# A change to a kernel

A Trainium2 kernel in Tile for eight cores. Each change is traced through the code before it is run; then its result is given, and at the end why.

## The inputs

From the reference program:

~~~python
D_MODEL = 1024
BATCH = 1
SEQ = 1024
DEPTH = 2
GRID_W = 64
CTX_LEN = 256
N_MIXERS = 2
D_RNN = 1024
RG_HEADS = 8
RG_BLOCK = D_RNN // RG_HEADS
RG_CONV = 4
RG_C = 8.0
POOL_WINDOWS = (2, 4, 8, 16)
N_POOL_GROUPS = len(POOL_WINDOWS)
POOL_GROUP = D_MODEL // N_POOL_GROUPS
D_FF = 3 * D_MODEL
FFN_CONV = 3
N_MOD = 6
N_RG_LAYERS = (DEPTH + 1) // 2
N_POOL_LAYERS = DEPTH // 2
EPS = 1e-6
kernel_name = "hybrid_rglru_pool_dit_trunk"
_drawn_inputs = setup_float32
def setup_float32(seed: int = 0) -> dict:
    key = jax.random.key(0)
    ks = iter(jax.random.split(key, 32))
    f32 = jnp.float32
    def nrm(shape, scale):
        return jax.random.normal(next(ks), shape, f32) * scale
    a0 = jax.random.uniform(next(ks), (N_RG_LAYERS, 2, D_RNN), f32, 0.9, 0.999)
    return {
        "x": nrm((BATCH, SEQ, D_MODEL), 1.0),
        "c": nrm((BATCH, D_MODEL), 1.0),
        "ctx": nrm((BATCH, CTX_LEN, D_MODEL), 1.0),
        "c_ctx": nrm((D_MODEL,), 1.0),
        "ada_w": nrm((DEPTH, D_MODEL, N_MOD * D_MODEL), 0.5 * D_MODEL ** -0.5),
        "ada_b": nrm((DEPTH, N_MOD * D_MODEL), 0.01),
        "norm_pre_mix": 1.0 + nrm((DEPTH, D_MODEL), 0.05),
        "norm_post_mix": 1.0 + nrm((DEPTH, D_MODEL), 0.05),
        "norm_pre_ffn": 1.0 + nrm((DEPTH, D_MODEL), 0.05),
        "norm_post_ffn": 1.0 + nrm((DEPTH, D_MODEL), 0.05),
        "rg_w_in": nrm((N_RG_LAYERS, D_MODEL, 2 * D_RNN), D_MODEL ** -0.5),
        "rg_conv_w": nrm((N_RG_LAYERS, RG_CONV, D_RNN), RG_CONV ** -0.5),
        "rg_conv_b": nrm((N_RG_LAYERS, D_RNN), 0.01),
        "rg_gate_a_w": nrm((N_RG_LAYERS, 2, RG_HEADS, RG_BLOCK, RG_BLOCK), RG_BLOCK ** -0.5),
        "rg_gate_a_b": nrm((N_RG_LAYERS, 2, D_RNN), 0.01),
        "rg_gate_x_w": nrm((N_RG_LAYERS, 2, RG_HEADS, RG_BLOCK, RG_BLOCK), RG_BLOCK ** -0.5),
        "rg_gate_x_b": nrm((N_RG_LAYERS, 2, D_RNN), 0.01),
        "rg_lambda": jnp.log(a0) - jnp.log1p(-a0),
        "rg_w_out": nrm((N_RG_LAYERS, D_RNN, D_MODEL), D_RNN ** -0.5),
        "pool_w": nrm((N_POOL_LAYERS, N_POOL_GROUPS, POOL_GROUP, POOL_GROUP), POOL_GROUP ** -0.5),
        "pool_b": nrm((N_POOL_LAYERS, D_MODEL), 0.01),
        "pool_scale": 1.0 + nrm((N_POOL_LAYERS, D_MODEL), 0.1),
        "ffn_w_up": nrm((DEPTH, D_MODEL, 2 * D_FF), D_MODEL ** -0.5),
        "ffn_conv_w": nrm((DEPTH, FFN_CONV, D_FF), FFN_CONV ** -0.5),
        "ffn_conv_b": nrm((DEPTH, D_FF), 0.01),
        "ffn_w_down": nrm((DEPTH, D_FF, D_MODEL), D_FF ** -0.5),
    }
def setup_float32(seed=0):
    import zlib
    import numpy as np
    out = dict(_drawn_inputs(seed))
    spreads = {}
    factors = {'ctx': 4.244,
     'norm_post_mix': 2.679,
     'norm_post_ffn': 2.917,
     'rg_conv_b': 6.093,
     'rg_gate_a_b': 39.289,
     'rg_gate_x_b': 23.543,
     'pool_b': 8.0,
     'ffn_conv_b': 8.0}
    for name, (base, spread) in spreads.items():
        noise = np.random.default_rng([zlib.crc32(name.encode()), seed]).standard_normal(out[name].shape)
        drawn = base * np.exp(spread * noise) if base else spread * noise
        out[name] = __import__('jax').numpy.asarray(drawn.astype(out[name].dtype))
    for name, factor in factors.items():
        out[name] = (out[name] * factor).astype(out[name].dtype)
    return out
def setup_inputs():
    return {k: jnp.asarray(v).astype(jnp.bfloat16) for k, v in setup_float32(0).items()}
~~~

## The kernel

This version passes the check below. Parts that the changes do not touch are left out, as marked.

~~~python
import numpy as np
import concourse.bass as bass
import concourse.tile as tile
from concourse import mybir
from concourse.libnrt import PhysicalAddress, get_dma_mask_from_physical, logical_to_physical_core_id
F32 = mybir.dt.float32
BF = mybir.dt.bfloat16
A = mybir.ActivationFunctionType
OP = mybir.AluOpType
ET = mybir.EngineType
GROUPS = [list(range(8))]
EPS = 1e-6
LNEXP = "natural_log_exp_and_others"
S8 = ("core_a", "core_b", "hbm")
CUT = ((0, 24), (24, 72), (72, 128))
WINDOWS = (2, 4, 8, 16)
PIECE = ((0, 80), (80, 128))
LEAD = 128 - CUT[1][1] - 2
RUN = LEAD + CUT[0][1] - 1
def input_shard_spec():
    return {
        "x": (None, S8, None),
# ... lines 23 to 40 left out
        def band(n):
            t = np.arange(n)
            lo, hi = np.clip(t - w // 2, 0, n), np.clip(t + w // 2, 0, n)
            s = np.arange(n)[:, None]
            return ((s >= lo[None]) & (s < hi[None])).astype(np.float32), (hi - lo).astype(np.float32)
# ... lines 46 to 57 left out
    ins = {k: t[tuple(slice(None) for _ in t.shape)] for k, t in ins.items()}
# ... lines 59 to 68 left out
def body(tc, nc, ins, out, tabs, pid, P):
    v, act, pe, gp, sp = nc.vector, nc.scalar, nc.tensor, nc.gpsimd, nc.sync
    def after(d, on):
        tc.add_manual_dep(
            d.ins, on.ins.name,
            mybir.DependencyInfo(mybir.DependencyClass.Sync, mybir.DependencyReason.DATA),
            reason="order")
        return d
    def pt(shape, dt, name, **kw):
        return P.tile(shape, dt, name=name, **kw)
    class Exchange:
        def __init__(self, outs_):
            self.outs = outs_
            self.cm = tc.collective(replica_groups=GROUPS, shared_outs=outs_, sems=len(outs_))
        def __enter__(self):
            self.cc = self.cm.__enter__()
            return self
        def __exit__(self, *a):
            return self.cm.__exit__(*a)
        def send(self, i, mine, **kw):
            n = self.cc.remote_dma_broadcast_einops(self.outs[i], mine, remote_sem=self.cc.sems[i], **kw)
            self.cc.wait_inc(self.cc.sems[i], n, acquire=[self.outs[i]])
    GATHER = dict(repeat="R p f -> S p R f")
# ... lines 92 to 110 left out
    def carve(o, shape):
        n = int(np.prod(shape[1:]))
        t = arenaC[:, o:o + n]
        return t.rearrange("p (k n) -> p k n", k=shape[1]) if len(shape) == 3 else t
    winr = carve(0, [128, 8, 128])
    wing = carve(1024, [128, 8, 128])
    wlr = carve(2048, [128, 8, 128])
    wlg = carve(3072, [128, 8, 128])
    wc = carve(4096, [128, 8, 128])
    gw = pt([128, 4, 128], BF, "gw")
    gp.dma_start(out=ra_[16:112, :], in_=ins["ada_b"].rearrange("l (a b) -> (l a) b", b=128))
    gp.dma_start(out=ra_[0:16, :], in_=ins["norm_pre_mix"].rearrange("l (a b) -> (l a) b", b=128))
    sp.dma_start(out=x_in[:], in_=ins["x"][0])
    sp.dma_start(out=r0[0:1, :], in_=ins["c"])
    sp.dma_start(out=r0[1:2, :], in_=ins["c_ctx"].rearrange("(a b) -> a b", a=1))
    sp.dma_start(out=adaA, in_=ins["ada_w"][0, :, 0:2048])
    sp.dma_start(out=winr, in_=wiv[:, :, bass.ds(pid * 128 + 1024, 128)])
    sp.dma_start(out=ctx_in, in_=ins["ctx"][0])
# ... lines 129 to 134 left out
        sp.dma_start(out=rs_[o:o + n, :], in_=src)
    gp.memset(ident[:], 0.0)
    gp.affine_select(out=ident[:], in_=ident[:], compare_op=OP.not_equal, fill=1.0, base=0,
                     pattern=[[-1, 128]], channel_multiplier=1)
# ... lines 139 to 146 left out
    parS = pt([128, 11], F32, "parS")
# ... lines 148 to 152 left out
    xT = [pt([128, 8, b - a], BF, f"xT{c}") for c, (a, b) in enumerate(CUT)]
    xall = [pt([128, 8, 8, b - a], BF, f"xall{c}", tag=f"xall{c}") for c, (a, b) in enumerate(CUT)]
    resT = pt([128, 8, 128], BF, "resT")
    x1T = pt([128, 8, 128], BF, "x1T")
    x1 = pt([128, 1024], BF, "x1")
    x2 = None
# ... lines 159 to 163 left out
    mod1 = pt([128, 48], F32, "mod1")
    def small(name, n=1, p=128):
        return pt([p, n], F32, name)
    def by_core(t, c):
        return t.rearrange("p (r t) -> p r t", r=8)[:, :, CUT[c][0]:CUT[c][1]]
    def cols(ps, c):
        return ps[:, 0:8 * (CUT[c][1] - CUT[c][0])]
    def cols_r(ps, c):
        return cols(ps, c).rearrange("p (r i) -> p r i", r=8)
    def halves(t):
        return [t[:, 0:512], t[:, 512:1024]]
    def adab(l, o, n):
        return parA[:, 16 + 48 * l + o:16 + 48 * l + o + n]
    def mcols(l, j):
        return mod0[:, 8 * j:8 * j + 8, 0] if l == 0 else mod1[:, 8 * j:8 * j + 8]
    def pool_rstd(parts, n, name):
        m = small(name + "_m", p=n)
        v.tensor_scalar(m[:], parts[0], parts[1], EPS, OP.add, OP.add)
        r = small(name + "_r", p=n)
        gp.tensor_tensor(r[:], m[:], mhalf[0:n, :], OP.pow)
        return r
    def prefetch(func):
        act.activation(junk[:], epsc[:], func)
    def warm(n, ps, on=None):
        for i in range(n):
            m = pe.matmul(ps[:, 0:512], lhsT=ones_s[:], rhs=wz[:], start=True, stop=True)
            if i == 0 and on is not None:
                after(m, on)
    def make_row(name, gate, gain, eng):
        gc = small(name + "_c", 8)
        eng.tensor_tensor(gc[:], gate, gain, OP.mult)
        hi = pt([128, 8], BF, name + "_hi")
        eng.tensor_copy(hi[:], gc[:])
        lo = small(name + "_lo", 8)
        eng.tensor_tensor(lo[:], gc[:], hi[:], OP.subtract)
        d = pt([128, 2, 8, 128], BF, name + "_d", tag="rowdiag")
        for i, t in enumerate((hi, lo)):
            eng.tensor_tensor(d[:, i], ident[:].unsqueeze(1).to_broadcast([128, 8, 128]),
                              t[:].unsqueeze(2).to_broadcast([128, 8, 128]), OP.mult)
        row = pt([128, 1024], F32, name)
        ps = {}
        def spread(h, ps_of):
            ps[h] = ps_of(f"{name}_p{h}")
            for i in range(2):
                pe.matmul(ps[h][:], lhsT=ones_s[:], rhs=d[:, i, 4 * h:4 * h + 4, :], start=(i == 0), stop=(i == 1))
        def finish(h):
            act.copy(row[:, 512 * h:512 * h + 512], ps[h][:])
        return row, spread, finish
    def load_up(l, gate):
        wv = ins["ffn_w_up"][l].rearrange("(k p) n -> p k n", p=128)
        for j in range(2):
            for q in range(2):
                d = sp.dma_start(out=wup[l][:, 4 * q:4 * q + 4, 384 * j:384 * j + 384],
                                 in_=wv[:, 4 * q:4 * q + 4, bass.ds(pid * 384 + 3072 * j, 384)])
                after(d, gate)
    def down_pieces(l):
# ... lines 220 to 222 left out
        def load(n, gate):
            for _ in range(min(n, len(todo))):
                m, q = todo.pop(0)
                after(sp.dma_start(out=ts[m][:, 2 * q:2 * q + 2, :], in_=wv[m][:, 2 * q:2 * q + 2, :]), gate)
        return ts, load
    def shift_col(l):
        sh = pt([128, 8], BF, f"shf{l}")
        gp.tensor_copy(sh[:], mcols(l, 3))
        return sh
    def up_bias(l, sh, ps):
        for m in range(6):
            for k in range(8):
                pe.matmul(ps[:, m:m + 1], lhsT=wup[l][:, k, 128 * m:128 * m + 128], rhs=sh[:, k:k + 1],
                          start=(k == 0), stop=(k == 7))
        b = small(f"upb{l}", 6)
        return b, lambda eng: (eng.copy if eng is act else eng.tensor_copy)(b[:], ps[:, 0:6])
    def up_fold(l):
        af = small(f"af{l}", 8)
        v.scalar_tensor_tensor(af[:], mcols(l, 4), 1.0, parB[:, 16 + 8 * l:24 + 8 * l], OP.add, OP.mult)
        def fold(ks, eng):
            for k in ks:
                w = wup[l][:, k, :]
                if eng is act:
                    act.activation(w, w, A.Copy, scale=af[:, k:k + 1])
                else:
                    v.tensor_scalar(w, w, af[:, k:k + 1], None, OP.mult)
        return fold
    with tc.sbuf_pool(name="rg", bufs=1) as B, tc.psum_pool(name="smps", bufs=2) as SM:
        def bt(shape, dt, name, **kw):
            return B.tile(shape, dt, name=name, **kw)
        def sm(shape, dt, name):
            return SM.tile(shape, dt, name=name, tag="sm")
        flat = lambda t: t[:].rearrange("p r k i -> p r (k i)")
        gA = bt([128, 8, 32], F32, "gA")
        call = bt([128, 8, 8, 32], BF, "call")
        ex = Exchange([gA[:]] + [flat(xall[c]) for c in range(3)] + [flat(call)])
        ex.__enter__()
        p0 = sm([128, 2], BF, "p0")
        pe.transpose(p0[:], r0[:], ident[0:2, 0:2])
        th0 = bt([128, 2], F32, "th0")
        s0 = [small(f"x0s{h}") for h in range(2)]
        act.activation(sq[:], x_in[:, 0:512], A.Square, scale=1.0 / 32.0, accum_out=s0[0][:])
        sqd = bt([128, 512], BF, "sqd")
        v.scalar_tensor_tensor(sqd[:], x_in[:, 512:1024], 1.0 / 1024.0, x_in[:, 512:1024], OP.mult, OP.mult,
                               accum_out=s0[1][:])
        act.activation(th0[:], p0[:], A.Tanh, scale=0.5)
        prefetch(A.Softplus)
        rx = pool_rstd([s0[0][:], s0[1][:]], 128, "x0")
        th1 = bt([128, 2], F32, "th1")
        v.tensor_scalar(th1[:], th0[:], 0.5, 0.5, OP.mult, OP.add)
        v.tensor_tensor(sil[:], th1[:], p0[:], OP.mult)
        zpool = tc.psum_pool(name="zps", bufs=1)
        Z = zpool.__enter__()
        def zt(name, n=512):
            return Z.tile([128, 512], F32, name=name)[:, 0:n]
        for h in range(2):
            v.tensor_scalar(halves(xhat)[h], halves(x_in)[h], rx[:], None, OP.mult)
        wps = zt("wps")
        warm(3, wps)
        mps = sm([128, 16, 2], F32, "mpsA")
        for i in range(16):
            pe.matmul(mps[:, i, :], lhsT=adaA[:, 128 * i:128 * i + 128], rhs=sil[:], start=True, stop=True)
        mA = bt([128, 32], F32, "mA")
        v.tensor_copy(mA[:], mps[:].rearrange("p i s -> p (i s)"))
        xp = sm([128, 8, 128], BF, "xp")
        for fb in range(8):
            pe.transpose(xp[:, fb, :], xhat[:, 128 * fb:128 * fb + 128], ident[:])
        for c in (0, 2, 1):
            v.tensor_copy(xT[c][:], xp[:, :, slice(*CUT[c])])
        for c in (None, 0, 2, 1):
            if c is None:
                ex.send(0, mA[:], **GATHER)
                continue
            ex.send(1 + c, xT[c][:].rearrange("p k i -> p (k i)"), **GATHER)
        sc0 = [small(f"c0s{h}", p=32) for h in range(2)]
        for h in range(2):
            act.activation((sq, sqb)[h][0:32, :], ctx_in[:, 512 * h:512 * h + 512], A.Square, scale=1.0 / 32.0,
                           accum_out=sc0[h][:])
        p1 = sm([128, 112], BF, "p1")
        pe.transpose(p1[:], ra_[:], ident[0:112, 0:112])
        warm(2, wps)
        p1s = sm([128, 11], BF, "p1s")
        pe.transpose(p1s[:], rs_[:], ident[0:11, 0:11])
        warm(3, wps)
        rl = bt([128, 9 * 128 + 4], BF, "rl")
        rc = bt([128, 259], BF, "rc")
        mAs = bt([128, 32], F32, "mAs")
        v.reduce_sum(mAs[:], gA[:].rearrange("p r f -> p f r"), axis=mybir.AxisListType.X)
        v.tensor_copy(parA[:], p1[:])
        v.tensor_tensor(mod0[:, 0:16, :], mAs[:].rearrange("p (i s) -> p i s", s=2),
                        adab(0, 0, 16).unsqueeze(2).to_broadcast([128, 16, 2]), OP.add)
        acol = bt([128, 2, 8], F32, "acol")
        shb = bt([128, 2, 8], BF, "shb")
        v.scalar_tensor_tensor(acol[:, 0], mod0[:, 8:16, 0], 1.0, parA[:, 0:8], OP.add, OP.mult)
        for s in range(2):
            gp.tensor_copy(shb[:, s], mod0[:, 0:8, s])
        rcx = pool_rstd([sc0[0][:], sc0[1][:]], 32, "c0")
        for k in range(8):
            if k < 7:
                v.tensor_scalar(wlr[:, k, :], winr[:, k, :], acol[:, 0, k:k + 1], None, OP.mult)
            else:
                act.activation(wlr[:, k, :], winr[:, k, :], A.Copy, scale=acol[:, 0, k:k + 1])
        chat = arenaC[0:32, 5120:6144]
        act.activation(chat, ctx_in[:], A.Copy, scale=rcx[:])
        v.scalar_tensor_tensor(acol[:, 1], mod0[:, 8:16, 1], 1.0, parA[:, 0:8], OP.add, OP.mult)
        cps = sm([128, 8, 32], BF, "cps")
        cT = bt([128, 8, 32], BF, "cT")
        rec = {c: zt(f"rec{c}") for c in (0, 2, 1)}
        rlv = rl[:, LEAD + 2:LEAD + 1026]
        pb = sm([128, 4], F32, "pb")
        zb = bt([128, 4], F32, "zb")
        def z_mm(c):
            for k in range(8):
                z = pe.matmul(cols(rec[c], c), lhsT=wlr[:, k, :], rhs=xall[c][:, :, k, :],
                              start=(k == 0), stop=(k == 7))
            return z
        def z_out(c):
            act.activation(by_core(rlv, c), cols_r(rec[c], c), A.Identity, bias=zb[:, 0:1])
        for s in range(2):
            for k in range(8):
                pe.matmul(pb[:, s:s + 1], lhsT=winr[:, k, :], rhs=shb[:, s, k:k + 1], start=(k == 0), stop=(k == 7))
        v.tensor_copy(zb[:, 0:2], pb[:, 0:2])
        z = z_mm(0)
        for fb in range(8):
            pe.transpose(cps[:, fb, :], chat[:, 128 * fb:128 * fb + 128], ident[0:32, 0:32])
        for k in range(8):
            v.tensor_scalar(wc[:, k, :], winr[:, k, :], acol[:, 1, k:k + 1], None, OP.mult)
        v.tensor_copy(cT[:], cps[:])
        v.tensor_copy(parS[:], p1s[:])
        hb = bt([128, 4], F32, "hb")
        v.tensor_scalar(hb[:], parS[:, 5:9], 0.5, None, OP.mult)
        dg = bt([128, 4, 128], BF, "dg")
        for k in range(4):
            v.tensor_scalar(dg[:, k, :], ident[:], parS[:, k:k + 1], None, OP.mult)
        for t, a, b, n in ((rl, LEAD + 2, LEAD + 1026, 9 * 128 + 4), (rc, 2, 258, 259)):
            v.memset(t[:, 0:a], 0.0)
            v.memset(t[:, b:n], 0.0)
        cl = bt([128, 2], F32, "cl")
        cln = bt([128, 2], F32, "cln")
        ex.send(4, cT[:].rearrange("p k i -> p (k i)"), **GATHER)
        for d in range(2):
            for j, key in enumerate(("rg_gate_a_w", "rg_gate_x_w")):
                after(sp.dma_start(out=gw[:, 2 * d + j, :], in_=ins[key][0, d, 0]), z)
        z = z_mm(2)
        ex.__exit__(None, None, None)
        z_out(0)
        spl = bt([128, 2], F32, "spl")
        act.activation(spl[:], parS[:, 9:11], A.Softplus, scale=-1.0)
        prefetch(A.Tanh)
        z_out(2)
        after(sp.dma_start(out=wing, in_=wiv[:, :, bass.ds(pid * 128, 128)]), z)
        after(sp.dma_start(out=adaB, in_=ins["ada_w"][0, :, 2048:6144]), z)
        for o, n, src in (
                (0, 16, ins["norm_post_mix"].rearrange("l (a b) -> (l a) b", b=128)),
                (16, 16, ins["norm_pre_ffn"].rearrange("l (a b) -> (l a) b", b=128)),
                (32, 16, ins["norm_post_ffn"].rearrange("l (a b) -> (l a) b", b=128)),
                (48, 18, ins["ffn_conv_w"].rearrange("l k (m b) -> (l k m) b", b=128)),
                (66, 6, ins["ffn_conv_b"].rearrange("l (m b) -> (l m) b", b=128))):
            after(sp.dma_start(out=rb_[o:o + n, :], in_=src), z)
        load_up(0, z)
        ub = bt([128, 1536], BF, "ub")
        cb = parS[:, 4:5]
        def runs(t, at, last):
            w = t[:, at:at + 9 * 128].rearrange("p (j i) -> p j i", i=128)
            return w[:, 0:8, RUN:128] if last else w[:, :, 0:RUN]
        UB = 256 - LEAD
        sa = [bt([128, 1280], BF, f"sa{k}", tag=tg)[:, 0:5 * RUN].rearrange("p (j i) -> p j i", i=RUN)
              for k, tg in enumerate(("w0", "m0", "w1", "m1"))]
        VJ = 5
        def tap(k):
            return runs(rl, k, False)[:, 0:VJ]
        act.activation(sa[1], tap(1), A.Identity, scale=parS[:, 1:2], bias=cb)
        v.tensor_scalar(sa[0], tap(0), parS[:, 0:1], None, OP.mult)
        v.scalar_tensor_tensor(sa[2], tap(2), parS[:, 2:3], sa[0], OP.mult, OP.add)
        v.scalar_tensor_tensor(sa[3], tap(3), parS[:, 3:4], sa[2], OP.mult, OP.add)
        v.tensor_tensor(runs(ub, UB, False)[:, 0:VJ], sa[1], sa[3], OP.add)
        v.tensor_scalar(cl[:], spl[:], 4.0, None, OP.mult)
        v.tensor_scalar(cln[:], spl[:], -4.0, None, OP.mult)
        z_mm(1)
        cva = zt("cva", (9 - VJ) * RUN).rearrange("p (j i) -> p j i", i=RUN)
        for k in range(4):
            pe.matmul(cva, lhsT=dg[:, k, :], rhs=runs(rl, k, False)[:, VJ:9], start=(k == 0), stop=(k == 3))
        z_out(1)
        act.activation(runs(ub, UB, False)[:, VJ:9], cva, A.Identity, bias=cb)
        cvl = sm([128, 8, 128 - RUN], F32, "cvl")
        for k in range(4):
            pe.matmul(cvl[:], lhsT=dg[:, k, :], rhs=runs(rl, k, True), start=(k == 0), stop=(k == 3))
        v.tensor_scalar(runs(ub, UB, True), cvl[:], cb, None, OP.add)
        zpool.__exit__(None, None, None)
        gpool = tc.psum_pool(name="rgps", bufs=2, reuse_waits="tile")
        PS = gpool.__enter__()
        def gate_tile(d, which):
            return PS.tile([128, 1536], F32, name=f"gt{d}{which}", tag="big")
        def gate_runs(ps, d, last):
            o, i = runs(ps, 256 - 256 * d, last), runs(ub, UB, last)
            n = 8 if last else 9
            edges = [e for e in ((0, 2, 6, n) if d == 0 else (0, 4, 8, 9)) if e <= n]
            for a, b in zip(edges, edges[1:]):
                pe.matmul(o[:, a:b], lhsT=gw[:, 2 * d, :], rhs=i[:, a:b], start=True, stop=True)
        def gate_mm(d, which):
            ps = gate_tile(d, which)
            base = 0 if d == 0 else 256
            cuts = (LEAD, 512, 1024, LEAD + 1280)
            for a, b in zip(cuts, cuts[1:]):
                pe.matmul(ps[:, a:b], lhsT=gw[:, 2 * d + which, :], rhs=ub[:, base + a - LEAD:base + b - LEAD],
                          start=True, stop=True)
            return ps
        def gate_act(ps, d, which):
            th = bt([128, 1280], BF, f"th{d}{which}", tag=f"thi{d}")
            act.activation(th[:], ps[:, LEAD:LEAD + 1280], A.Tanh, scale=0.5, bias=hb[:, 2 * which + d:2 * which + d + 1])
            return th
        thf = [bt([128, 1408], F32, f"th{d}0", tag=f"thr{d}") for d in range(2)]
        def th_part(d, part):
            if part is None:
                at = LEAD + 1024 * d
                o, i = thf[d][:, at:at + 256], gtc[:, d]
            else:
                o, i = (runs(t, 256 - 256 * d, part) for t in (thf[d], gt[d]))
            act.activation(o, i, A.Tanh, scale=0.5, bias=hb[:, d:d + 1])
        gt = [gate_tile(d, 0) for d in range(2)]
        for d in range(2):
            gate_runs(gt[d], d, False)
            th_part(d, False)
        for d in range(2):
            gate_runs(gt[d], d, True)
            th_part(d, True)
        rec3 = sm([128, 256], F32, "rec3")
        for k in range(8):
            pe.matmul(rec3[:], lhsT=wc[:, k, :], rhs=call[:, :, k, :], start=(k == 0), stop=(k == 7))
        v.tensor_scalar(rc[:, 2:258], rec3[:], zb[:, 1:2], None, OP.add)
        cvc = sm([128, 256], F32, "cvc")
        for k in range(4):
            pe.matmul(cvc[:], lhsT=dg[:, k, :], rhs=rc[:, k:k + 256], start=(k == 0), stop=(k == 3))
        v.tensor_scalar(ub[:, 0:256], cvc[:], cb, None, OP.add)
        gp.tensor_copy(ub[:, 1280:1536], ub[:, 0:256])
        gtc = sm([128, 2, 256], F32, "gtc")
        for d in range(2):
            pe.matmul(gtc[:, d], lhsT=gw[:, 2 * d, :], rhs=ub[:, 0:256], start=True, stop=True)
        for d in range(2):
            th_part(d, None)
        def exp_a(d, thr):
            a = bt([128, 1280], F32, f"a{d}")
            act.activation(a[:], thr, A.Exp, scale=cln[:, d:d + 1], bias=cln[:, d:d + 1])
            return a
        def tanh_t(d, thr):
            t = bt([128, 1280], BF, f"t{d}")
            act.activation(t[:], thr, A.Tanh, scale=cl[:, d:d + 1], bias=cl[:, d:d + 1])
            return t
        def w_of(d, thi):
            w = bt([128, 1280], BF, f"w{d}", tag=f"w{d}")
            v.scalar_tensor_tensor(w[:], thi[:], 1.0, ub[:, 256 * d:256 * d + 1280], OP.add, OP.mult)
            return w
        def q_of(d, a, eng):
            q = bt([128, 1280], BF, f"q{d}")
            eng.tensor_tensor(q[:], a[:], a[:], OP.mult)
            return q
        def v_of(d, q, t):
            v.scalar_tensor_tensor(t[:], q[:], 1.0, t[:], OP.add, OP.mult)
            return t
        thr0, thr1 = (t[:, LEAD:LEAD + 1280] for t in thf)
# ... lines 483 to 490 left out
        for k in range(8):
            v.tensor_scalar(wlg[:, k, :], wing[:, k, :], acol[:, 0, k:k + 1], None, OP.mult)
        q0 = q_of(0, a0, v)
        q1 = q_of(1, a1, gp)
        w0 = w_of(0, thi0)
        v0 = v_of(0, q0, t0)
        w1 = w_of(1, thi1)
        v1 = v_of(1, q1, t1)
        pbg = sm([128, 1], F32, "pbg")
        for k in range(8):
            pe.matmul(pbg[:], lhsT=wing[:, k, :], rhs=shb[:, 0, k:k + 1], start=(k == 0), stop=(k == 7))
        v.tensor_copy(zb[:, 2:3], pbg[:])
        mB = bt([128, 32], F32, "mB")
        mpsB = sm([128, 32], F32, "mpsB")
        for i in range(32):
            zB = pe.matmul(mpsB[:, i:i + 1], lhsT=adaB[:, 128 * i:128 * i + 128], rhs=sil[:, 0:1], start=True, stop=True)
        v.tensor_copy(zb[:, 2:3], pbg[:])
        gB = bt([128, 8, 32], F32, "gB")
        gM1 = bt([128, 8, 48], F32, "gM1")
        ex = Exchange([gB[:], gM1[:], gya[0][:], gya[1][:]])
        ex.__enter__()
        act.copy(mB[:], mpsB[:])
        ex.send(0, mB[:], **GATHER)
        wov = ins["rg_w_out"][0].rearrange("(k p) n -> p k n", p=128)
        for q in range(2):
            after(sp.dma_start(out=ada1[:, 3072 * q:3072 * q + 3072], in_=ins["ada_w"][1, :, 3072 * q:3072 * q + 3072]), zB)
        gpt = PS.tile([128, 1536], F32, name="gps", tag="big")
        gps = [gpt[:, 512 * c:512 * c + 512] for c in range(3)]
        for c in range(3):
            for k in range(8):
                zg = pe.matmul(cols(gps[c], c), lhsT=wlg[:, k, :], rhs=xall[c][:, :, k, :], start=(k == 0), stop=(k == 7))
        for q in range(4):
            after(sp.dma_start(out=w_out[:, 2 * q:2 * q + 2, :], in_=wov[:, 2 * q:2 * q + 2, :]), zg)
        xrp = sm([128, 8, 128], BF, "xrp")
        for fb in range(8):
            pe.transpose(xrp[:, fb, :], x_in[:, 128 * fb:128 * fb + 128], ident[:])
        pB = sm([128, 72], BF, "pB")
        pe.transpose(pB[:], rb_[:], ident[0:72, 0:72])
        mm1 = bt([128, 48], F32, "mm1")
        mps1 = PS.tile([128, 512], F32, name="mps1", tag="big")
        for i in range(48):
            pe.matmul(mps1[:, i:i + 1], lhsT=ada1[:, 128 * i:128 * i + 128], rhs=sil[:, 0:1], start=True, stop=True)
        half = 640
        def mul_w(d, lo, hi, b, w, eng=v):
            eng.tensor_tensor(b[:, lo:hi], b[:, lo:hi], w[:, lo:hi], OP.mult)
        def scan_part(d, lo, hi, b, h, a, first):
            if d == 0:
                init = 0.0 if first else h[:, lo - 1:lo]
                return v.tensor_tensor_scan(h[:, lo:hi], a[:, lo:hi], b[:, lo:hi], init, OP.mult, OP.add)
            init = 0.0 if first else h[:, hi:hi + 1]
            s = slice(hi - 1, lo - 1 if lo else None, -1)
            return v.tensor_tensor_scan(h[:, s], a[:, s], b[:, s], init, OP.mult, OP.add)
        m0, m1 = (bt([128, 1280], BF, f"m{d}", tag=f"m{d}") for d in range(2))
        h0, h1 = (bt([128, 1280], BF, f"h{d}", tag=f"thr{d}") for d in range(2))
        act.activation(m0[:, 0:half], v0[:, 0:half], A.Sqrt, scale=0.25)
        act.activation(m1[:, half:1280], v1[:, half:1280], A.Sqrt, scale=0.25)
        act.activation(m0[:, half:1280], v0[:, half:1280], A.Sqrt, scale=0.25)
        act.activation(m1[:, 0:half], v1[:, 0:half], A.Sqrt, scale=0.25)
        act.copy(parB[:], pB[:])
        act.copy(mm1[:], mps1[:, 0:48])
        mul_w(0, 0, half, m0, w0)
        scan_part(0, 0, half, m0, h0, a0, True)
        def fold_sum(g, dst, bias):
            for n in (4, 2, 1):
                gp.tensor_tensor(g[:, 0:n], g[:, 0:n], g[:, n:2 * n], OP.add)
            gp.tensor_tensor(dst, g[:, 0], bias, OP.add)
        fold_sum(gB, mod0[:, 16:48, 0], adab(0, 16, 32))
        mul_w(1, half, 1280, m1, w1, gp)
        mul_w(0, half, 1280, m0, w0, gp)
        mul_w(1, 0, half, m1, w1, gp)
        scan1 = scan_part(1, half, 1280, m1, h1, a1, True)
        scan_part(0, half, 1280, m0, h0, a0, False)
        ex.send(1, mm1[:], **GATHER)
        gg = bt([128, 1024], BF, "gg")
        for c in range(3):
            act.activation(by_core(gg[:], c), cols_r(gps[c], c), A.Gelu_apprx_tanh, bias=zb[:, 2:3])
        act.copy(resT[:], xrp[:])
        wps = PS.tile([128, 1536], F32, name="wps2", tag="big")
        warm(3, wps, on=scan1)
        ubias0, upb0 = up_bias(0, shift_col(0), sm([128, 512], F32, "ub0"))
        upb0(act)
        warm(5, wps)
        lat = [t.rearrange("p (r t) -> p r t", r=8) for t in (h0[:, 256:1280], h1[:, 0:1024], gg[:])]
        def out_part(i, rs, eng):
            lo, hi = ((0, C0), (C0, 128))[i]
            f, b, g = (t[:, rs, lo:hi] for t in lat)
            eng.tensor_tensor(gy[i][:, rs], f, b, OP.add)
            eng.tensor_tensor(gy[i][:, rs], gy[i][:, rs], g, OP.mult)
        gy = [bt([128, 8, n], BF, f"gy{i}") for i, n in enumerate((C0, 128 - C0))]
        out_part(1, slice(5, 8), gp)
        scan_part(1, 0, half, m1, h1, a1, False)
        out_part(0, slice(0, 8), v)
        out_part(1, slice(0, 5), v)
        for i in range(2):
            ex.send(2 + i, gy[i][:].rearrange("p r t -> p (r t)"), **A2A)
        ex.__exit__(None, None, None)
        Gf, Gf_spread, Gf_done = make_row("Gf0", mcols(0, 5), parB[:, 32:40], gp)
        fold_sum(gM1, mod1[:], adab(1, 0, 48))
        sh1 = shift_col(1)
        act.preload_act_table_set(LNEXP)
        gm = small("gm0", 8)
        v.tensor_tensor(gm[:], mcols(0, 2), parB[:, 0:8], OP.mult)
        up_fold(0)(range(8), v)
        gpool.__exit__(None, None, None)
    with tc.sbuf_pool(name="ffn", bufs=1, reuse_waits="tile") as C, \
            tc.psum_pool(name="fps", bufs=1, reuse_waits="tile") as PS:
        def ct(shape, dt, name, **kw):
            return C.tile(shape, dt, name=name, **kw)
        def ps_up(name, shape=(128, 512), dt=F32):
            return PS.tile(list(shape), dt, name=name, tag="up", bufs=6)
        def ps_y(name, shape=(128, 512)):
            return [PS.tile(list(shape), F32, name=f"{name}{h}", tag="y", bufs=2) for h in range(2)]
        def stage_feat(name, mm, gcol, xres, xnew, ex, base, loads, side, fill, late):
# ... lines 604 to 606 left out
            t = [dict() for _ in range(3)]
            def tmp(key, h):
                t[h][key] = ct([128, 8, ns[h]], BF, f"{name}{key}{h}", tag=f"st{key}{h}")
                return t[h][key]
            def mms(h, fbs):
                if h not in y:
                    y[h] = (PS.tile([128, 8, ns[h]], F32, name=f"{name}y{h}", tag="y", bufs=2) if h < 2
                            else ps_up(f"{name}y2", (128, 8, ns[h])))
                for fb in fbs:
                    mm(y[h], fb, h)
            def mean(h, i, key):
                msp[h, i] = ps_up(f"{name}ms{h}{i}", (128, ns[h]))
                for fb in range(8):
                    pe.matmul(msp[h, i][:], lhsT=ones_s[:], rhs=t[h][key][:, fb, :], start=(fb == 0), stop=(fb == 7))
            def rs(h, i):
                l = ct([128, 64], F32, f"{name}l{h}{i}", tag=f"stl{h}{i}")[:, 0:ns[h]]
                act.activation(l, msp[h, i][:], A.Ln, bias=epsc[:], scale=1.0 / 1024.0 if i else 1.0)
                r = ct([128, 64], BF, f"{name}r{h}{i}", tag=f"str{h}{i}")[:, 0:ns[h]]
                act.activation(r, l, A.Exp, scale=-0.5)
                return r.unsqueeze(1).to_broadcast([128, 8, ns[h]])
            def square(h):
                act.activation(tmp("sa", h)[:], y[h][:], A.Square, scale=1.0 / 32.0)
            def square2(h):
                v.tensor_tensor(tmp("sb", h)[:], xnew[:, :, hs[h]], xnew[:, :, hs[h]], OP.mult)
            def gain(h):
                v.tensor_tensor(tmp("yg", h)[:], y[h][:], gcol[:].unsqueeze(2).to_broadcast([128, 8, ns[h]]), OP.mult)
            def combine(h, r):
                tt = tmp("t", h)
                v.tensor_tensor(tt[:], t[h]["yg"][:], r, OP.mult)
                v.tensor_tensor(xnew[:, :, hs[h]], tt[:], xres[:, :, hs[h]], OP.add)
            def send(h, r):
                i = v.tensor_tensor(xT[h][:], xnew[:, :, hs[h]], r, OP.mult)
                ex.send(base + h, xT[h][:].rearrange("p k i -> p (k i)"), **GATHER)
                return i
            mms(0, range(8))
# ... lines 642 to 672 left out
            def step0():
                mean(1, 1, "sb")
                send(1, rs(1, 1))
            def step1():
                mean(2, 0, "sa")
                combine(2, rs(2, 0))
                square2(2)
            def mix2():
                mms(2, range(8))
                gain(2)
                square(2)
            def last():
                mean(2, 1, "sb")
                send(2, rs(2, 1))
                ex.__exit__(None, None, None)
            return {0: step0, 1: mix2, 3: step1, 6: last} if side else {0: step0, 1: step1, 5: last}
        def to_tokens(src, dst, name):
            ps = ps_up(name, (128, 1024), BF)
            for fb in range(8):
                pe.transpose(ps[:, 128 * fb:128 * fb + 128], src[:, fb, :], ident[:])
            act.copy(dst[:], ps[:])
        def ffn(l, wd, load_wd, ubias, name, steps):
            wf = wup[l]
            ub = [ct([128, 1026], BF, f"{name}u{m}", tag=f"ub{m}") for m in range(3)]
# ... lines 697 to 700 left out
            def up(j, c, nload):
                ps = ps_up(f"{name}up{j}{c}")
                for k in range(8):
                    i = pe.matmul(cols(ps, c), lhsT=wf[:, k, 128 * j:128 * j + 128], rhs=xall[c][:, :, k, :],
                                  start=(k == 0), stop=(k == 7))
                load_wd(nload, i)
                return ps
            def evac(ps, j, c):
                dst = ub[j][:, 1:1025] if j < 3 else vb[j - 3][:]
                act.activation(by_core(dst, c), cols_r(ps, c), A.Identity, bias=ubias[:, j:j + 1])
            def cw(k, m):
                o = 48 + 9 * l + 3 * k + m
                return parB[:, o:o + 1]
# ... lines 714 to 725 left out
            def gelu(m, c1):
                g = ct([128, 1024], BF, f"{name}g{m}", tag="g", bufs=2)
                act.activation(g[:], c1[:], A.Gelu_apprx_tanh)
                gl[m] = g
            def glu(m, ex):
                a = ct([128, 1024], BF, f"{name}a{m}", tag="a", bufs=2)
                i = v.tensor_tensor(a[:], gl[m][:], vb[m][:], OP.mult)
                ex.send(m, a[:], **A2A)
                return i
            for i in range(12):
                c, j = divmod(i, 6)
                evac(up(j, c, (2, 2, 2, 1, 1, 1)[j] if c else 0), j, c)
                if i in steps:
                    steps[i]()
                if i == max(steps):
                    prefetch(A.Gelu_apprx_tanh)
            ps = [up(j, 2, 1) for j in range(6)]
            rv = [ct([128, 8, 128], BF, f"{name}ra{m}", tag=f"ra{m}") for m in range(3)]
            with Exchange([t[:] for t in rv]) as ex:
                evac(ps[0], 0, 2)
                c0 = conv(0)
                evac(ps[1], 1, 2)
                gelu(0, c0)
                c1 = conv(1)
                evac(ps[2], 2, 2)
                evac(ps[3], 3, 2)
                gelu(1, c1)
                glu(0, ex)
                c2 = conv(2)
                evac(ps[4], 4, 2)
                glu(1, ex)
                gelu(2, c2)
                evac(ps[5], 5, 2)
                act.preload_act_table_set(LNEXP)
                last = glu(2, ex)
            return rv, last
        def down_tok(rv, wd, y):
            for m in range(3):
                for t, (lo, hi) in zip(y, YCUT):
                    for r in range(8):
                        pe.matmul(t, lhsT=rv[m][:, r, :], rhs=wd[m][:, r, lo:hi],
                                  start=(m == 0 and r == 0), stop=(m == 2 and r == 7))
        gate1 = []
        def mm_out(y, fb, h):
            lo, hi = CUT[h]
            for r in range(8):
                gate1.append(pe.matmul(y[:, fb, :], lhsT=w_out[:, r, 128 * fb:128 * fb + 128],
                                       rhs=gya[0][:, r, :] if h == 0 else gya[1][:, r, lo - C0:hi - C0], start=(r == 0), stop=(r == 7)))
        wd0, load_wd0 = down_pieces(0)
        pw = ct([128, 8, 256], BF, "pw")
        psc = ct([128, 1024], BF, "psc")
        pbr = ct([1, 1024], BF, "pbr")
        def load_pool(i):
            after(sp.dma_start(out=pw[:], in_=ins["pool_w"][0].rearrange("g (k p) n -> p (g k) n", p=128)), i)
            after(sp.dma_start(out=psc[:], in_=ins["pool_scale"].to_broadcast([128, 1024])), i)
            after(sp.dma_start(out=pbr[:], in_=ins["pool_b"]), i)
        ex = Exchange([flat(xall[c]) for c in range(3)])
        ex.__enter__()
        steps = stage_feat("T1", mm_out, gm, resT, x1T, ex, 0, lambda: load_wd0(2, gate1[0]), None,
                           (lambda: [Gf_spread(h, ps_up) for h in range(2)], lambda: None), load_pool)
        def step2():
            Gf_done(0)
            Gf_done(1)
        steps[4] = step2
        def step4():
            to_tokens(x1T, x1, "x1p")
        steps[6] = step4
        pbs = ct([128, 1024], BF, "pbs")
        gp.memset(pbs[:], 0.0)
        rv, first = ffn(0, wd0, load_wd0, ubias0, "f0", steps)
        YCUT = ((0, 512), (512, 768), (768, 1024))
        y = [t[:, 0:hi - lo] for t, (lo, hi) in zip(ps_y("f0y") + [ps_up("f0y2")], YCUT)]
        down_tok(rv, wd0, y)
        grp = pid // 2
        Q = pt([128, 8, 1024], BF, "Q", tag="big16")
        qv = tabs["q"][bass.ds(grp, 1)].rearrange("g (s p) n -> p (g s) n", p=128)
        for q in range(4):
            after(sp.dma_start(out=Q[:, 2 * q:2 * q + 2], in_=qv[:, 2 * q:2 * q + 2]), first)
        load_up(1, first)
        onehot = ct([128, 8], F32, "onehot")
        after(sp.dma_start(out=onehot[:], in_=tabs["oh"][bass.ds(pid, 1)].to_broadcast([128, 8])), first)
        ic = pt([128, 1024], F32, "ic", tag="rowdiag")
        after(sp.dma_start(out=ic[:], in_=tabs["ic"][bass.ds(grp, 1)].to_broadcast([128, 1024])), first)
        amod = small("amod", 8)
        v.scalar_tensor_tensor(amod[:], mcols(1, 1), 1.0, parA[:, 8:16], OP.add, OP.mult)
        wps = ps_up("wps4")
        warm(11, wps)
        x2 = pt([128, 1024], BF, "x2", tag="x2")
        yg = ct([128, 1024], F32, "T2yg", tag="yg")
        sy, sx = [small(f"T2sy{h}") for h in range(3)], [small(f"T2sx{h}") for h in range(2)]
        ey = small("T2ey")
        for h, (lo, hi) in enumerate(YCUT):
            act.activation(sqb[:, 0:hi - lo], y[h], A.Square, scale=1.0 / 32.0, accum_out=sy[h][:])
            v.tensor_tensor(yg[:, lo:hi], y[h], Gf[:, lo:hi], OP.mult)
            if h == 1:
                v.tensor_scalar(ey[:], sy[0][:], sy[1][:], EPS, OP.add, OP.add)
        def rstd(name, src, bias):
            r = small(name)
            act.activation(r[:], src, A.Ln, bias=bias)
            act.activation(r[:], r[:], A.Exp, scale=-0.5)
            return r
        r = rstd("T2r", sy[2][:], ey[:])
        t0 = ct([128, 512], BF, "T2t", tag="T2t")
        act.activation(t0[:], halves(yg)[0], A.Copy, scale=r[:])
        v.scalar_tensor_tensor(halves(x2)[1], halves(yg)[1], r[:], halves(x1)[1], OP.mult, OP.add)
        v.tensor_tensor(halves(x2)[0], t0[:], halves(x1)[0], OP.add)
        act.activation(sqb[:], halves(x2)[1], A.Square, scale=1.0 / 32.0, accum_out=sx[1][:])
        v.scalar_tensor_tensor(sq[:], halves(x2)[0], 1.0 / 1024.0, halves(x2)[0], OP.mult, OP.mult,
                               accum_out=sx[0][:])
        ex_ = small("T2ex")
        act.activation(ex_[:], sx[1][:], A.Identity, bias=epsc[:])
        r2 = rstd("T2r2", sx[0][:], ex_[:])
        v.tensor_scalar(xhat[:, 0:768], x2[:, 0:768], r2[:], None, OP.mult)
        act.activation(xhat[:, 768:1024], x2[:, 768:1024], A.Copy, scale=r2[:])
        xr = ct([128, 8, 128], BF, "xr")
        pr = [ct([128, 8, b - a], BF, f"pr{c}") for c, (a, b) in enumerate(CUT)]
        pT = [ct([128, 8, b - a], BF, f"pT{c}") for c, (a, b) in enumerate(CUT)]
        ex = Exchange([xr[:]] + [t[:] for t in pr] + [flat(xall[c]) for c in range(3)])
        ex.__enter__()
        if True:
            ex.send(0, xhat[:], **A2A)
# ... lines 847 to 881 left out
            def pool_out(c):
                v.scalar_tensor_tensor(pT[c][:], cols_r(pq[c], c), asel[:], by_core(ic[:], c), OP.mult, OP.mult)
                ex.send(1 + c, pT[c][:].rearrange("p r i -> p (r i)"), **A2A)
# ... lines 885 to 888 left out
        def side0():
            pool_mm(2, range(2))
            fold(range(2, 4), v)
        def after_first(i):
            pool_out(2)
            fold(range(5, 6), v)
        gate3 = []
        def mm_pool(y, fb, h):
            lo, hi = CUT[h]
            pe.matmul(y[:, fb, :], lhsT=pbs[:, 128 * fb:128 * fb + 128], rhs=ones_s[:, lo:hi], start=True, stop=False)
            for k in range(2):
                b = 2 * (fb // 2) + k
                gate3.append(pe.matmul(y[:, fb, :], lhsT=pws[:, b, 128 * (fb % 2):128 * (fb % 2) + 128],
                                       rhs=pr[h][:, b, :], start=False, stop=(k == 1)))
        wps = ps_up("wps6")
        steps = stage_feat("T3", mm_pool, gm1, resT, x1T, ex, 4, lambda: load_wd1(2, gate3[0]),
                           (side0, lambda: pool_mm(2, range(2, 8))),
                           (lambda: [warm(3, wps), fold(range(4, 5), v)], lambda: warm(1, wps)), after_first)
        def landing(h, g, tag, eng):
            lo, hi = PIECE[h]
            t = pt([128, 7, 512], BF, f"ev{h}{g}", tag=tag)[0:hi - lo]
            eng.memset(t, 0.0)
            return t
        dst = []
        xres = (x1, x2)
        def step4():
            for h, (lo, hi) in enumerate(PIECE):
                if h == 0:
                    dst.append([landing(0, 0, "big16", gp), landing(0, 1, "wup0", gp)])
                ps = ps_up(f"x3p{h}", (128, 1024), BF)
                for fb in range(8):
                    pe.transpose(ps[0:hi - lo, 128 * fb:128 * fb + 128], x1T[:, fb, lo:hi], ident[:])
                act.copy(xres[h][0:hi - lo, :], ps[0:hi - lo, :])
        steps[8] = step4
# ... lines 923 to 927 left out
        FBS = (slice(0, 6), slice(6, 8))
# ... lines 929 to 932 left out
        def clear(h):
            for g in range(2):
                pe.matmul(y[h][g].rearrange("p k i -> p (k i)"), lhsT=wz[:, 0:128],
                          rhs=wz[:, 0:(6, 2)[g] * np_[h]], start=True, stop=False)
        def down(h, m, fbs):
            for fb in fbs:
                for r in range(8):
                    pe.matmul(y[h][fb // 6][:, fb % 6, :], lhsT=wd1[m][:, r, 128 * fb:128 * fb + 128],
                              rhs=rv[m][:, r, slice(*PIECE[h])], start=False,
                              stop=(m == 2 and fb in (5, 7) and r == 7))
# ... lines 943 to 947 left out
            def gain(g):
                return v.tensor_tensor(yg_[:, FBS[g]], y[h][g],
                                       gm3[:, FBS[g]].unsqueeze(2).to_broadcast([128, (6, 2)[g], np_[h]]), OP.mult)
            def square(g):
                return act.activation(sa[:, FBS[g]], y[h][g], A.Square, scale=1.0 / 32.0)
# ... lines 953 to 956 left out
        def finish(h, sa, yg_):
            n = np_[h]
            if xop[h] is None:
                xop[h] = [PS.tile([128, 512], BF, name=f"xo{h}{g}", tag="y", bufs=2) for g in range(2)]
# ... lines 961 to 1009 left out
~~~

## The check

Each version is built for the chip and then run in the instruction-level simulator with its race detector on. The run must end, and the outputs must be finite and agree with the reference within bounds. A version can fail by a data race, a semaphore race, a deadlock, NaN or inf, wrong values, a read of memory that it has not written, or a refusal by the build. The simulator fills memory that was never written with NaN and refuses most reads of bytes that still belong to an earlier tile. Tile gives a tile its slot at its first write; tiles of one tag take their slots in the order in which the code first writes them, while other ready work may be reordered; a deadlock over slots is found when the kernel is built.

## Change 1, to the kernel above

~~~diff
--- before.py
+++ after.py
@@ -289,7 +289,7 @@
             pe.transpose(xp[:, fb, :], xhat[:, 128 * fb:128 * fb + 128], ident[:])
         for c in (0, 2, 1):
             v.tensor_copy(xT[c][:], xp[:, :, slice(*CUT[c])])
-        for c in (None, 0, 2, 1):
+        for c in (None, 0, 2):
             if c is None:
                 ex.send(0, mA[:], **GATHER)
                 continue
@@ -306,6 +306,7 @@
         warm(3, wps)
         rl = bt([128, 9 * 128 + 4], BF, "rl")
         rc = bt([128, 259], BF, "rc")
+        act.copy(parS[:], p1s[:])
         mAs = bt([128, 32], F32, "mAs")
         v.reduce_sum(mAs[:], gA[:].rearrange("p r f -> p f r"), axis=mybir.AxisListType.X)
         v.tensor_copy(parA[:], p1[:])
@@ -314,14 +315,11 @@
         acol = bt([128, 2, 8], F32, "acol")
         shb = bt([128, 2, 8], BF, "shb")
         v.scalar_tensor_tensor(acol[:, 0], mod0[:, 8:16, 0], 1.0, parA[:, 0:8], OP.add, OP.mult)
+        rcx = pool_rstd([sc0[0][:], sc0[1][:]], 32, "c0")
         for s in range(2):
             gp.tensor_copy(shb[:, s], mod0[:, 0:8, s])
-        rcx = pool_rstd([sc0[0][:], sc0[1][:]], 32, "c0")
         for k in range(8):
-            if k < 7:
-                v.tensor_scalar(wlr[:, k, :], winr[:, k, :], acol[:, 0, k:k + 1], None, OP.mult)
-            else:
-                act.activation(wlr[:, k, :], winr[:, k, :], A.Copy, scale=acol[:, 0, k:k + 1])
+            v.tensor_scalar(wlr[:, k, :], winr[:, k, :], acol[:, 0, k:k + 1], None, OP.mult)
         chat = arenaC[0:32, 5120:6144]
         act.activation(chat, ctx_in[:], A.Copy, scale=rcx[:])
         v.scalar_tensor_tensor(acol[:, 1], mod0[:, 8:16, 1], 1.0, parA[:, 0:8], OP.add, OP.mult)
@@ -338,17 +336,16 @@
             return z
         def z_out(c):
             act.activation(by_core(rlv, c), cols_r(rec[c], c), A.Identity, bias=zb[:, 0:1])
+        z_mm(0)
         for s in range(2):
             for k in range(8):
                 pe.matmul(pb[:, s:s + 1], lhsT=winr[:, k, :], rhs=shb[:, s, k:k + 1], start=(k == 0), stop=(k == 7))
         v.tensor_copy(zb[:, 0:2], pb[:, 0:2])
-        z = z_mm(0)
         for fb in range(8):
             pe.transpose(cps[:, fb, :], chat[:, 128 * fb:128 * fb + 128], ident[0:32, 0:32])
+        v.tensor_copy(cT[:], cps[:])
         for k in range(8):
             v.tensor_scalar(wc[:, k, :], winr[:, k, :], acol[:, 1, k:k + 1], None, OP.mult)
-        v.tensor_copy(cT[:], cps[:])
-        v.tensor_copy(parS[:], p1s[:])
         hb = bt([128, 4], F32, "hb")
         v.tensor_scalar(hb[:], parS[:, 5:9], 0.5, None, OP.mult)
         dg = bt([128, 4, 128], BF, "dg")
@@ -360,9 +357,7 @@
         cl = bt([128, 2], F32, "cl")
         cln = bt([128, 2], F32, "cln")
         ex.send(4, cT[:].rearrange("p k i -> p (k i)"), **GATHER)
-        for d in range(2):
-            for j, key in enumerate(("rg_gate_a_w", "rg_gate_x_w")):
-                after(sp.dma_start(out=gw[:, 2 * d + j, :], in_=ins[key][0, d, 0]), z)
+        ex.send(2, xT[1][:].rearrange("p k i -> p (k i)"), **GATHER)
         z = z_mm(2)
         ex.__exit__(None, None, None)
         z_out(0)
@@ -370,6 +365,9 @@
         act.activation(spl[:], parS[:, 9:11], A.Softplus, scale=-1.0)
         prefetch(A.Tanh)
         z_out(2)
+        for d in range(2):
+            for j, key in enumerate(("rg_gate_a_w", "rg_gate_x_w")):
+                after(sp.dma_start(out=gw[:, 2 * d + j, :], in_=ins[key][0, d, 0]), z)
         after(sp.dma_start(out=wing, in_=wiv[:, :, bass.ds(pid * 128, 128)]), z)
         after(sp.dma_start(out=adaB, in_=ins["ada_w"][0, :, 2048:6144]), z)
         for o, n, src in (
@@ -391,23 +389,28 @@
         VJ = 5
         def tap(k):
             return runs(rl, k, False)[:, 0:VJ]
+        rec3 = sm([128, 256], F32, "rec3")
+        for k in range(8):
+            pe.matmul(rec3[:], lhsT=wc[:, k, :], rhs=call[:, :, k, :], start=(k == 0), stop=(k == 7))
         act.activation(sa[1], tap(1), A.Identity, scale=parS[:, 1:2], bias=cb)
         v.tensor_scalar(sa[0], tap(0), parS[:, 0:1], None, OP.mult)
+        v.tensor_scalar(rc[:, 2:258], rec3[:], zb[:, 1:2], None, OP.add)
+        cva = zt("cva", (9 - VJ) * RUN).rearrange("p (j i) -> p j i", i=RUN)
+        for k in range(4):
+            pe.matmul(cva, lhsT=dg[:, k, :], rhs=runs(rl, k, False)[:, VJ:9], start=(k == 0), stop=(k == 3))
+        cvc = sm([128, 256], F32, "cvc")
+        for k in range(4):
+            pe.matmul(cvc[:], lhsT=dg[:, k, :], rhs=rc[:, k:k + 256], start=(k == 0), stop=(k == 3))
         v.scalar_tensor_tensor(sa[2], tap(2), parS[:, 2:3], sa[0], OP.mult, OP.add)
         v.scalar_tensor_tensor(sa[3], tap(3), parS[:, 3:4], sa[2], OP.mult, OP.add)
         v.tensor_tensor(runs(ub, UB, False)[:, 0:VJ], sa[1], sa[3], OP.add)
+        act.activation(runs(ub, UB, False)[:, VJ:9], cva, A.Identity, bias=cb)
+        v.tensor_scalar(ub[:, 0:256], cvc[:], cb, None, OP.add)
+        gp.tensor_copy(ub[:, 1280:1536], ub[:, 0:256])
         v.tensor_scalar(cl[:], spl[:], 4.0, None, OP.mult)
         v.tensor_scalar(cln[:], spl[:], -4.0, None, OP.mult)
         z_mm(1)
-        cva = zt("cva", (9 - VJ) * RUN).rearrange("p (j i) -> p j i", i=RUN)
-        for k in range(4):
-            pe.matmul(cva, lhsT=dg[:, k, :], rhs=runs(rl, k, False)[:, VJ:9], start=(k == 0), stop=(k == 3))
-        z_out(1)
-        act.activation(runs(ub, UB, False)[:, VJ:9], cva, A.Identity, bias=cb)
-        cvl = sm([128, 8, 128 - RUN], F32, "cvl")
-        for k in range(4):
-            pe.matmul(cvl[:], lhsT=dg[:, k, :], rhs=runs(rl, k, True), start=(k == 0), stop=(k == 3))
-        v.tensor_scalar(runs(ub, UB, True), cvl[:], cb, None, OP.add)
+        v.tensor_scalar(by_core(rlv, 1), cols_r(rec[1], 1), zb[:, 0:1], None, OP.add)
         zpool.__exit__(None, None, None)
         gpool = tc.psum_pool(name="rgps", bufs=2, reuse_waits="tile")
         PS = gpool.__enter__()
@@ -443,23 +446,18 @@
         for d in range(2):
             gate_runs(gt[d], d, False)
             th_part(d, False)
-        for d in range(2):
-            gate_runs(gt[d], d, True)
-            th_part(d, True)
-        rec3 = sm([128, 256], F32, "rec3")
-        for k in range(8):
-            pe.matmul(rec3[:], lhsT=wc[:, k, :], rhs=call[:, :, k, :], start=(k == 0), stop=(k == 7))
-        v.tensor_scalar(rc[:, 2:258], rec3[:], zb[:, 1:2], None, OP.add)
-        cvc = sm([128, 256], F32, "cvc")
-        for k in range(4):
-            pe.matmul(cvc[:], lhsT=dg[:, k, :], rhs=rc[:, k:k + 256], start=(k == 0), stop=(k == 3))
-        v.tensor_scalar(ub[:, 0:256], cvc[:], cb, None, OP.add)
-        gp.tensor_copy(ub[:, 1280:1536], ub[:, 0:256])
         gtc = sm([128, 2, 256], F32, "gtc")
         for d in range(2):
             pe.matmul(gtc[:, d], lhsT=gw[:, 2 * d, :], rhs=ub[:, 0:256], start=True, stop=True)
         for d in range(2):
             th_part(d, None)
+        cvl = sm([128, 8, 128 - RUN], F32, "cvl")
+        for k in range(4):
+            pe.matmul(cvl[:], lhsT=dg[:, k, :], rhs=runs(rl, k, True), start=(k == 0), stop=(k == 3))
+        v.tensor_scalar(runs(ub, UB, True), cvl[:], cb, None, OP.add)
+        for d in range(2):
+            gate_runs(gt[d], d, True)
+            th_part(d, True)
         def exp_a(d, thr):
             a = bt([128, 1280], F32, f"a{d}")
             act.activation(a[:], thr, A.Exp, scale=cln[:, d:d + 1], bias=cln[:, d:d + 1])
@@ -506,7 +504,7 @@
             zB = pe.matmul(mpsB[:, i:i + 1], lhsT=adaB[:, 128 * i:128 * i + 128], rhs=sil[:, 0:1], start=True, stop=True)
         v.tensor_copy(zb[:, 2:3], pbg[:])
         gB = bt([128, 8, 32], F32, "gB")
-        gM1 = bt([128, 8, 48], F32, "gM1")
+        gM1 = pt([128, 8, 48], F32, "gM1", tag="x2")
         ex = Exchange([gB[:], gM1[:], gya[0][:], gya[1][:]])
         ex.__enter__()
         act.copy(mB[:], mpsB[:])
@@ -585,8 +583,6 @@
             ex.send(2 + i, gy[i][:].rearrange("p r t -> p (r t)"), **A2A)
         ex.__exit__(None, None, None)
         Gf, Gf_spread, Gf_done = make_row("Gf0", mcols(0, 5), parB[:, 32:40], gp)
-        fold_sum(gM1, mod1[:], adab(1, 0, 48))
-        sh1 = shift_col(1)
         act.preload_act_table_set(LNEXP)
         gm = small("gm0", 8)
         v.tensor_tensor(gm[:], mcols(0, 2), parB[:, 0:8], OP.mult)
@@ -783,13 +779,16 @@
         ex.__enter__()
         steps = stage_feat("T1", mm_out, gm, resT, x1T, ex, 0, lambda: load_wd0(2, gate1[0]), None,
                            (lambda: [Gf_spread(h, ps_up) for h in range(2)], lambda: None), load_pool)
+        def step4():
+            to_tokens(x1T, x1, "x1p")
+            gp.tensor_copy(sh1[:], mcols(1, 3))
+        steps[6] = step4
+        sh1 = pt([128, 8], BF, "shf1")
         def step2():
             Gf_done(0)
             Gf_done(1)
+            fold_sum(gM1, mod1[:], adab(1, 0, 48))
         steps[4] = step2
-        def step4():
-            to_tokens(x1T, x1, "x1p")
-        steps[6] = step4
         pbs = ct([128, 1024], BF, "pbs")
         gp.memset(pbs[:], 0.0)
         rv, first = ffn(0, wd0, load_wd0, ubias0, "f0", steps)
~~~

### Trace

1. The hunks in the diff's order.
 - Send loop: entry 1 is dropped, so outputs 0, 1 and 3 go here.
 - `act.copy(parS[:], p1s[:])` is added early on ScalarE, and the VectorE copy goes.
 - `rcx` moves ahead of `shb`, and `wlr` k=7 moves to VectorE.
 - `z_mm(0)` precedes `pb` and its result is unnamed; `cT` precedes `wc`.
 - The `gw` loads move below `z_out(2)`; `ex.send(2, xT[1])` follows send 4.
 - `rec3`, `rc`, `cva`, `cvc` and both ctx writes to `ub` move before `z_mm(1)`; `z_out(1)` becomes a VectorE add; `cvl` and the `True` gate runs move after `gtc`.
 - `gM1` moves to pool P, tag `x2`, 1536 B.
 - `fold_sum(gM1...)` moves to ffn step 4, and the `sh1` copy to step 6.

2. Sends. Each output has its own semaphore, `remote_sem=self.cc.sems[i]`, so order shifts no count. The new order is 0, 1, 3, 4, 2 on every core. Could send 2 be starved behind send 4? Send 4 needs `cT`, then `cps`, `chat`, `rcx` and `sc0`, none of them from output 2. `xT[1]` was written by the copy loop from `xp` and is not rewritten until `stage_feat`. The first reader of `xall[1]` is `z_mm(1)`, coded after send 2 and its `wait_inc(... acquire=...)`, so nothing circles.

3. Name `z`. The first use after the change is `after(sp.dma_start(out=gw...), z)`, below `z = z_mm(2)`. The dropped binding from `z_mm(0)` had only the moved `gw` loop as user. `gw` is first read in `gate_runs`, coded later, so the load is a tracked producer.

4. `parS`. ScalarE may read PSUM at any dtype; the Trainium skill's PSUM page states this, and the output is SBUF fp32. `p1s` is written by its transpose first. All readers of `parS` (`hb`, `dg`, `spl`, `sa` and the uses of `cb`) come later. Tag `sm` has two slots: `p1`, `p1s`, then `pb`, then `cps`. `pb` or `cps` needs `p1s` released by this copy, which waits only for the transpose and earlier ScalarE squares of `ctx_in`. The slots clear.

5. `sm` order afterwards: `rec3`, `cvc`, `gtc`, `cvl`, `pbg`. `rec3` and `cvc` take the slots of `pb` and `cps`, released by `zb` and `cT`. `rec3` is released by the `rc` add, `cvc` by `ub[:, 0:256]`. `gtc` needs that same `ub`, and `cvl` needs a slot that `cvc` has given up. `gtc` is released by the two `th_part(d, None)` calls, which need only `hb` and `thf`. Does any reader wait on a later tile of the tag? `rc` needs `zb`, which was filled from `pb`; none does. `cvl` is 8·51·4 = 1632 B, within a bank.

6. Is `cva` before chunk 1 premature? LEAD = 128−72−2 = 54 and RUN = 54+24−1 = 77. `rlv` starts at column 56. A `False` run at tap k reads columns 128j+k to 128j+k+76, at most offset 79. Offsets 0..55 hold tokens 72..127 of core j−1 (chunk 2), and 56..79 hold tokens 0..23 of core j (chunk 0). For j=0 the first 56 columns are the memset zeros. For j=8, k=3 the last is 1103 of 1156, and columns from 1080 on are zeros. Only `z_out(0)`, `z_out(2)` and the memsets are needed, and all are coded earlier.

7. `cvl` reads offsets 77..130, which include chunk 1 at 80..127. Its writer is now `v.tensor_scalar(by_core(rlv, 1), cols_r(rec[1], 1), zb[:, 0:1], None, OP.add)`: 8·48 = 384 columns, one PSUM tensor input, SBUF output, the same bias add. It is coded before `cvl`. Legal and ordered.

8. Overlap inside `ub`. UB = 202. Run j=0 writes 202..278, overlapping ctx columns 202..255 with values that are not the ctx result. Which write lands last? The VectorE `tensor_tensor` into runs 0:5 is coded before `v.tensor_scalar(ub[:, 0:256], ...)`, so ctx wins. Run j=8 writes 1226..1302 on ScalarE, and `gp.tensor_copy(ub[:, 1280:1536], ...)` is coded after it, so ctx wins again. The late `True` runs cover 279..329 for j=0, 663..713 for j=3 and 1175..1225 for j=7, touching neither ctx region. Both orders cross same-tile dependencies that Tile tracks.

9. `thf` has the same overlap. For d=0 the `False` runs start at 256, and j=0 also writes 256..309; `th_part(0, None)` writes 54..309 afterwards. For d=1, j=8 writes 1024..1100, and `None` then writes 1078..1333. `True` for d=0 starts at 333 and ends at 1279; for d=1 it ends at 1023. So moving `None` ahead of `True` cannot overwrite ctx gates, while it still follows both `False` calls. The span 54..1333 is wholly covered.

10. PSUM of the gates. `True` matmuls go into banks already read by `th_part(d, False)`; each is a lone group, `start=True, stop=True`. The PSUM page says `first_mm` clears bits and not data, so completed neighbours survive. `zpool` has five one-bank names plus two `sm` banks, as before. Its last readers, of `rec[1]` and `cva`, precede its exit.

11. `gM1`. In tag `x2` the later `x2` takes 2048 B, so nothing grows on that evidence. P's slot count and any unseen user of this tag are in left-out lines. `gM1` is filled by `ex.send(1, mm1[:])` with its acquire, and read by `fold_sum` in step 4. `x2` is first written after `ffn(0)` returns, behind that reader. `gM1` leaves pool `rg`, which closes before ffn, and P stays open.

12. `mod1` and `sh1`. With `side` None the dictionary is {0, 1, 5}; keys 4 and 6 are added, so max is 6. Trip 0 runs `step0`, trip 4 `step2` (writes `mod1`), trip 5 `last`, trip 6 `step4` (reads `mcols(1, 3)`). Does anyone read `mod1` sooner? The first printed reader otherwise is `amod`, after ffn. `sh1` is bound by `pt(...)` before `ffn` is called, so the closure resolves. The second `def step4` later does not alter the stored function. GPSIMD touches SBUF only.

13. Remaining edits: `wlr` k=7 uses the same scale on VectorE; `rcx` needs `sc0`, coded above; `cT` before `wc` shares no bytes with it.

14. Weighing: no fault followed to a failure. The riskiest new accesses are the run writes overlapping ctx columns in `ub`; they are closed by `v.tensor_scalar(ub[:, 0:256], ...)` and the following `gp.tensor_copy`, both coded after the runs. Residual doubt lies in hidden users of tag `x2` and left-out readers of `mod1`. The forecast is that the version passes.

Verdict before the run: it passes the check (chance of passing: 89 in 100).

### Result

The version passed the check.

## Why change 1 passed

A near version read memory that it had not written, or went out of bounds:

~~~text
concourse.bass_interp.WorkerFailure: Worker process crashed during simulation: 1 (exit code 1), 2 (exit code 1), 5 (exit code 1), 6 (exit code 1), 7 (exit code 1), 8 (exit code 1)
Worker 1 raised RuntimeError: Attempt to read data for sbuf tensor rc_252 (id: 59) accessed memory that's partially uninitialized
(The other workers' errors are in this exception's `raised`, and on stderr.)
~~~

From that version to this one:

~~~diff
--- before.py
+++ after.py
@@ -393,4 +393,7 @@
         for k in range(8):
             pe.matmul(rec3[:], lhsT=wc[:, k, :], rhs=call[:, :, k, :], start=(k == 0), stop=(k == 7))
+        act.activation(sa[1], tap(1), A.Identity, scale=parS[:, 1:2], bias=cb)
+        v.tensor_scalar(sa[0], tap(0), parS[:, 0:1], None, OP.mult)
+        v.tensor_scalar(rc[:, 2:258], rec3[:], zb[:, 1:2], None, OP.add)
         cva = zt("cva", (9 - VJ) * RUN).rearrange("p (j i) -> p j i", i=RUN)
         for k in range(4):
@@ -399,7 +402,4 @@
         for k in range(4):
             pe.matmul(cvc[:], lhsT=dg[:, k, :], rhs=rc[:, k:k + 256], start=(k == 0), stop=(k == 3))
-        act.activation(sa[1], tap(1), A.Identity, scale=parS[:, 1:2], bias=cb)
-        v.tensor_scalar(sa[0], tap(0), parS[:, 0:1], None, OP.mult)
-        v.tensor_scalar(rc[:, 2:258], rec3[:], zb[:, 1:2], None, OP.add)
         v.scalar_tensor_tensor(sa[2], tap(2), parS[:, 2:3], sa[0], OP.mult, OP.add)
         v.scalar_tensor_tensor(sa[3], tap(3), parS[:, 3:4], sa[2], OP.mult, OP.add)
@@ -780,8 +780,4 @@
         steps = stage_feat("T1", mm_out, gm, resT, x1T, ex, 0, lambda: load_wd0(2, gate1[0]), None,
                            (lambda: [Gf_spread(h, ps_up) for h in range(2)], lambda: None), load_pool)
-        def step2():
-            Gf_done(0)
-            Gf_done(1)
-        steps[4] = step2
         def step4():
             to_tokens(x1T, x1, "x1p")
~~~

The place where this version could most easily have broken is `rc`. Its memsets write only columns 0, 1 and 258. Columns 2 to 257 have one writer, `v.tensor_scalar(rc[:, 2:258], rec3[:], zb[:, 1:2], None, OP.add)`. The four `cvc` matmuls read `rc[:, k:k + 256]`, from columns 0..255 at k=0 to 3..258 at k=3. In this version the write is coded above them, so Tile records a write-then-read dependency and TensorE waits for VectorE.

The near version coded the same write below the `cvc` loop. A read cannot depend on a write traced after it, so the matmuls met the two zero columns beside unwritten bytes. The message says so: `rc_252` "accessed memory that's partially uninitialized". It names the tensor but not the reader; the `cvc` matmul is the only printed one.

The starting kernel had the same write directly before its `cvc` loop, and the change keeps that pair in order while moving both ahead of `z_mm(1)`. The deciding rule comes from the code and the message: the producer must stand before its reader in the traced order.

On a chip. No chip run of this version is shown, and a pass in the simulator leaves that open.

The trace in hindsight. The forecast was right. One word of step 14 is wrong: the run writes that overlap ctx columns of `ub` are not "new", since the starting kernel made them too, ahead of the same two ctx writes. Steps 8 and 9 recount correctly (202..278, 1226..1302, 54..309, 1078..1333), as does step 6 (54, 77, last column 1103). The trace did not reach the near fault, though: step 5 notes that `rc` needs `zb` and which slots are released, but never states that the `rc` add stands above the `cvc` reads. The risk it ranked first, the `ub` overlap, is a real ordering and holds. Step 11 left P's slot count and other users of tag `x2` open, and step 14 adds hidden readers of `mod1`; for this build and run in the simulator, the pass settles all three.

To carry over. When a change reorders a chain of producer and consumer statements, check for each moved read that the write of every column it covers stands above it, and not only an edge memset that covers part of the tile.
